# A change to a kernel

A Trainium2 kernel in raw Bass. Each change is traced through the code before it is run; then its result is given, and at the end why.

## The inputs

From the reference program:

~~~python
D_MODEL = 1024
BATCH = 1
SEQ = 256
DEPTH = 2
M_HEADS = 4
M_HEAD_DIM = 256
M_WIDTH = M_HEADS * M_HEAD_DIM
M_CHUNK = 128
CONV_WIDTH = 5
ATT_SLOTS = 8
ATT_HEAD_DIM = 64
ATT_PATTERNS = ((128, 1), (512, 4), (2048, 16))
N_PATTERNS = 3
ATT_HEADS = ATT_SLOTS * N_PATTERNS
ATT_WIDTH = ATT_HEADS * ATT_HEAD_DIM
ATT_OUT = ATT_SLOTS * ATT_HEAD_DIM
D_FF = -(-8 * D_MODEL // (3 * 256)) * 256
DN_ALPHA = (2 * DEPTH) ** 0.25
DN_BETA = (8 * DEPTH) ** -0.25
LN_EPS = 1e-5
NEG = -1e30
IN_SECTIONS = (2 * M_WIDTH, M_WIDTH, M_WIDTH, 4 * M_HEADS, 3 * ATT_WIDTH, 2 * D_MODEL)
N_IN = sum(IN_SECTIONS)
CTX_LEN = 256
GRID_W = 64
N_MIXERS = 4
MLP_HIDDEN = 4 * D_MODEL
N_MOD = 6
NORM_EPS = 1e-6
NEG_INF = -1e30
ATTN_HEADS = 16
ATTN_KV_HEADS = 4
ATTN_GROUP = ATTN_HEADS // ATTN_KV_HEADS
HEAD_DIM = D_MODEL // ATTN_HEADS
WINDOW = 128
ATTN_BLOCK = 128
ROPE_BASE = 10000.0
ROPE_AXIS_DIM = HEAD_DIM // 2
ROPE_FREQS = ROPE_AXIS_DIM // 2
GLA_HEADS = 4
GLA_VAL_DIM = D_MODEL
def setup_inputs(seed=0):
    out = dict(first_inputs(seed))
    for name, value in second_inputs(seed + 1).items():
        if name != "x":
            out[name + "_2"] = value
    return out
def setup_inputs(seed=0):
    import zlib
    import numpy as np
    out = dict(_drawn_inputs(seed))
    spreads = {}
    factors = {'conv_w': 5.326,
     'conv_b': 58.199,
     'gn_w': 8.0,
     'b_ada': 5.21,
     'g_pre_mix_2': 4.575,
     'g_post_mix_2': 6.206,
     'g_pre_mlp_2': 6.005,
     'g_post_mlp_2': 6.824,
     'attn_sink_2': 8.0,
     'gla_gate_bias_2': 3.632,
     'gla_g_norm_2': 40.021}
    for name, (base, spread) in spreads.items():
        noise = np.random.default_rng([zlib.crc32(name.encode()), seed]).standard_normal(out[name].shape)
        drawn = base * np.exp(spread * noise) if base else spread * noise
        out[name] = jnp.asarray(drawn.astype(out[name].dtype))
    for name, factor in factors.items():
        out[name] = (out[name] * factor).astype(out[name].dtype)
    return out
~~~

## The kernel

This version passes the check below. Parts that the changes do not touch are left out, as marked.

~~~python
import concourse.bass as bass
import concourse.mybir as mybir
import numpy as np
from contextlib import ExitStack
F32 = mybir.dt.float32
ALU = mybir.AluOpType
ACT = mybir.ActivationFunctionType
AX = mybir.AxisListType
P = 128
D = 1024
KD = D // P
T = 256
NT = T // P
DEPTH = 2
# ... lines 15 to 19 left out
M_HEADS, M_DIM = 4, 256
# ... lines 21 to 24 left out
A_WIDTH = NPAT * SLOTS * A_DIM
# ... lines 26 to 30 left out
COL_GATE = COL_O + M_WIDTH
COL_A = COL_GATE + 4 * M_HEADS
COL_GB = COL_A + 3 * A_WIDTH
RES = 2
SLOPES = np.exp2(-8.0 * np.arange(1, NPAT * SLOTS + 1, dtype=np.float32) / (NPAT * SLOTS)).astype(np.float32).reshape(NPAT, SLOTS)
RING = 7
# ... lines 37 to 39 left out
KH = KD // 2
# ... lines 41 to 82 left out
def half_panels():
    return [(l, w, k0 + h, half_of(k), c0, cols) for l, w, k0, k, c0, cols in PANELS for h in range(0, k, half_of(k))]
# ... lines 85 to 133 left out
    at, out = 0, {}
# ... lines 135 to 140 left out
M, ARENA = memory([("RING", RING * KH * PW), ("ADAW", ADA_SLOTS * 2 * CK), ("CROW", 3 * CK),
                   ("SMALL", SMALL2), ("CST", max(NCST, 2 * P + 3 * KH * T)),
                   ("ADAC", 6 * KD), ("ADACX", 6 * KD), ("COLS", 3 * KD), ("GROW", 2 * D),
                   ("H", NT * D), ("PAR", NPAR),
                   ("STAT", 32), ("GATE", 288), ("UT", KD * T), ("QK", 16 * T), ("SIG", KD * T), ("AQ", 12 * T),
                   ("AK", 12 * T), ("VM", NT * M_WIDTH), ("VA", NT * A_WIDTH), ("WORK", 12 * T)])
# ... lines 147 to 151 left out
STAGES = [*(f"layer {l}" for l in range(DEPTH)), "attn", "gla"]
def minis(n):
    return [(h, s) for h in range(M_HEADS) for s, lag in ((3, 5), (2, 4), (1, 3), (0, 1)) if n == 2 * h + lag]
# ... lines 155 to 158 left out
class Progress:
# ... lines 160 to 167 left out
    def drained(self, key):
        if key is None:
            return self.step()
        self.marks[Progress.phase, "drainer", key] = self.engine
        return self.step(key + " drained")
    def at(self, name):
        return self.marks.get((Progress.phase, self.engine, name), 1)
# ... lines 175 to 180 left out
    def of(self, phase, name):
        return self.marks.get((phase, self.engine, name), 1)
def program(nc, a, out, marks):
    with ExitStack() as ctx:
        def sem(name):
            return ctx.enter_context(nc.semaphore(name))
        arena = ctx.enter_context(nc.sbuf_tensor("arena", [P, ARENA], F32))
        banks = [ctx.enter_context(nc.psum_tensor(f"bank{i}", [P, 512], F32)) for i in range(8)]
        pe_of, act_of, dve_of = ({s: sem(f"{e}_done {s}") for s in STAGES} for e in ("pe", "act", "dve"))
        rows1_in, rows2_in = sem("rows1_in"), sem("rows2_in")
        panel_in = [sem(f"panel{i}_in") for i in range(RING)]
        panels_free = sem("panels_free")
        ada_in = [sem(f"ada{i}_in") for i in range(ADA_SLOTS)]
        start_in = [sem(f"start{ft}_in") for ft in range(KD)]
        ada_free = sem("ada_free")
        cst_in, out_done = sem("cst_in"), sem("out_done")
# ... lines 197 to 202 stand in the diff
        small_in, par2_in = sem("small_in"), sem("par2_in")
        row_out, row_in = sem("row_out"), sem("row_in")
        decay_out, decay_in = sem("decay_out"), sem("decay_in")
        gate_rows = nc.dram_tensor("gate_rows", (len(GATE_ROWS), D), F32).ap()
        decay_rows = nc.dram_tensor("decay_rows", (DEPTH, 4 * PW), F32).ap()
        PE, AC, DV = (Progress(n, marks) for n in ("pe", "act", "dve"))
        def area(start, *shape):
            n = int(np.prod(shape))
            v = arena[:, start:start + n]
            if len(shape) == 1:
                return v
            names = "abcd"[:len(shape)]
            return v.rearrange(f"p ({' '.join(names)}) -> p {' '.join(names)}", **dict(zip(names, shape)))
        ring = area(M["RING"], RING, KH, PW)
# ... lines 217 to 227 left out
        grow = area(M["GROW"], 2, D)
# ... lines 229 to 239 left out
        UT = area(M["UT"], KD, T)
        QK = area(M["QK"], 16, T)
        SIG = area(M["SIG"], KD, T)
        AQ = area(M["AQ"], 12, T)
        AK = area(M["AK"], 12, T)
# ... lines 245 to 247 left out
        VA = area(M["VA"], NT, A_WIDTH)
# ... lines 249 to 253 left out
        def by_residue(x):
            return x.rearrange("p (m r) -> p r m", r=RES)
        def in_classes(x):
            return x.rearrange("p (r m) -> p r m", r=RES)
# ... lines 258 to 319 left out
        g1 = G0 + 11264
# ... lines 321 to 329 left out
        gv_sums = {i: area(at, KH, T) for i, at in ((5, G0 + 1024), (6, G0 + 8192), (7, g1 + 2816), (4, g1 + 3840))}
# ... lines 331 to 338 left out
        def start_panel(q):
# ... lines 340 to 342 left out
            return area(M["QK"] + (n - 1) * 2 * CK if n < 6 else M["VA"] + (n - 6) * 2 * CK, 2, CK)
        def slot(n, k, cols):
            if cols == WIDE:
                return ring[:, n % RING, :, :].rearrange("p a b -> p (a b)").unsqueeze(1)
            return ring[:, n % RING, :k, :cols]
        def half_source(job, q):
            return a["w_ada"][job, q * HP:q * HP + HP, :].rearrange("(c p) k -> p c k", p=P)
        def settled(engine, stage):
            engine.wait_ge(pe_of[stage], PE.of(stage, "end"))
            engine.wait_ge(act_of[stage], AC.of(stage, "end"))
            engine.wait_ge(dve_of[stage], DV.of(stage, "end"))
        def combos(stage, nh):
            return [area(M["CST"] + 2 * P + KH * nh * i, KH, nh) for i in range(3)]
# ... lines 356 to 361 stand in the diff
        down_k = [half_of(min(KD, FFT - KD * kg)) for kg in range(3)]
        down_sum = area(M["SIG"], KH, 2 * P)
        down_at = {5: M["SIG"] + 1024, 6: M["SIG"] + 1536, 4: M["VA"] + 2048, 7: M["VA"] + 2560}
        down_out = area(M2["UT2"], KD, 2 * T)
        up_x = [UT[:, KH * j:KH * j + KH, P * n:P * n + P] for j in range(2) for n in range(2)]
        up_sums = {i: area(M["QK"] + KH * P * j, KH, P) for j, i in enumerate((5, 6, 7, 4))}
        UP = [(name, p) for p in range(5) for name in ("W1", "W3")]
        spare_sum = area(M["SIG"] + 1024, KH, 2 * P)
# ... lines 370 to 404 left out
        def tile(key):
            return banks[marks.get((Progress.phase, "bank", key), 0)]
        block = ctx.enter_context(nc.Block())
        @block.tensor
        def _(pe):
            st = {"next": 0, "tenant": {}, "held": set(), "panel": 0, "free": 0}
            def open_tile(key, b=None):
                if b is None:
                    b = st["next"]
                    while b in st["held"]:
                        b = (b + 1) % 8
                    st["next"] = (b + 1) % 8
                if b in st["tenant"]:
                    drained(*st["tenant"][b])
                st["tenant"][b] = key, Progress.phase
                marks[Progress.phase, "bank", key] = b
                return banks[b]
            def mm(out, lhsT, rhs, start=True, stop=True, done=None, t=False):
                if t:
                    ins = nc.tensor.transpose(out, lhsT, rhs)
                else:
                    ins = nc.tensor.matmul(out, lhsT, rhs, start=start, stop=stop)
                if done:
                    ins.then_inc(pe_done, PE.step(done + " full"))
                elif st["free"]:
                    ins.then_inc(panels_free, st["free"])
                    st["free"] = 0
            def panel(k=KD):
                w = []
                for h in range(0, k, half_of(k)):
                    n = st["panel"]
                    st["panel"] += 1
                    pe.wait_ge(panel_in[n % RING], 16 * (n // RING + 1))
                    w += [ring[:, n % RING, i, :] for i in range(half_of(k))]
                return w
            def wide():
                n = st["panel"]
                st["panel"] += 1
                pe.wait_ge(panel_in[n % RING], 16 * (n // RING + 1))
# ... lines 444 to 446 left out
            def drained(key, stage=None):
                stage = stage or Progress.phase
                who = marks.get((stage, "drainer", key))
                if who == "act":
                    pe.wait_ge(act_of[stage], AC.of(stage, key + " drained"))
                if who == "dve":
                    pe.wait_ge(dve_of[stage], DV.of(stage, key + " drained"))
            def feature_tiles(key, w, n, x, k=KD, cols=0):
                ps = open_tile(key)
                for j in range(2):
                    for i in range(k):
                        mm(ps[:, j * T:j * T + T], w[i][:, cols + (2 * n + j) * P:cols + (2 * n + j + 1) * P], x[:, i, :],
                           start=(i == 0), stop=(i == k - 1), done=key if j == 1 and i == k - 1 else None)
# ... lines 460 to 490 left out
            def pe_mini(h, s):
                if s == 0:
                    pe.wait_ge(act_done, AC.at("silu 7"))
                    ps = open_tile(f"S {h}")
                    for tt in range(NT):
                        for i in range(2):
                            mm(ps[:, tt * T:tt * T + T], QK[:, 2 * h + i, tt * P:tt * P + P], QK[:, 8 + 2 * h + i, :],
                               start=(i == 0), stop=(i == 1), done=f"S {h}" if tt and i else None)
                elif s == 1:
                    pe.wait_ge(dve_done, DV.at(f"P {h}"))
                    ps = open_tile(f"PTT {h}")
                    for j in range(4):
                        mm(ps[:, j * P:j * P + P], Pm[:, j % 2, (j // 2) * P:(j // 2) * P + P], ident, t=True,
                           done=f"PTT {h}" if j == 3 else None)
                elif s == 2:
                    pe.wait_ge(act_done, AC.at(f"PTT {h} drained"))
                    if h == 0:
                        for n in range(4):
                            pe.wait_ge(act_done, AC.at(f"VM {n} drained"))
                    ps = open_tile(f"HV {h}")
                    for tt in range(NT):
                        for i in range(NT):
                            mm(ps[:, tt * T:tt * T + T], PTm[:, i, tt * P:tt * P + P], VM[:, i, h * M_DIM:(h + 1) * M_DIM],
                               start=(i == 0), stop=(i == 1), done=f"HV {h}" if tt and i else None)
                else:
                    pe.wait_ge(dve_done, DV.at(f"hn {h}"))
                    ps = open_tile(f"HT {h}")
                    for j in range(4):
                        mm(ps[:, j * P:j * P + P], hn[:, j % 2, (j // 2) * P:(j // 2) * P + P], ident, t=True,
                           done=f"HT {h}" if j == 3 else None)
            pe.sem_inc(panels_free, RING)
            pe.wait_ge(cst_in, 16)
            for l in range(DEPTH):
                PE.start(f"layer {l}")
                stage = f"layer {l}"
                pe_done, act_done, dve_done = pe_of[stage], act_of[stage], dve_of[stage]
                if l:
                    pe.wait_ge(dve_of[f"layer {l - 1}"], DV.of(f"layer {l - 1}", "ln2 0"))
                    tile_transposes("T", 0)
# ... lines 530 to 541 left out
                else:
# ... lines 543 to 548 left out
                    pe.wait_ge(dve_of[f"layer {l - 1}"], DV.of(f"layer {l - 1}", "ln2 1"))
                    tile_transposes("T", 1)
                for k in range(KD):
# ... lines 552 to 562 left out
                    for n in range(4):
                        if k == 0:
                            tiles[o_keys[n]] = open_tile(o_keys[n])
                        for j in range(2):
                            c = M_WIDTH + (2 * n + j) * P
                            mm(tiles[o_keys[n]][:, j * T:j * T + T], wides[k][:, c:c + P], UT[:, k, :],
# ... lines 569 to 577 left out
                for tt in range(NT):
                    for i in range(KD):
                        mm(ps[:, tt * 16:tt * 16 + 16], UT[:, i, tt * P:tt * P + P], w_gate[:, i, :],
                           start=(i == 0), stop=(i == KD - 1), done="G" if tt == 1 and i == KD - 1 else None)
                for p in range(4):
                    w = panel()
                    for n in range(2):
                        feature_tiles(f"QK {2 * p + n}", w, n, UT)
                        if p == 0 and n == 1:
# ... lines 587 to 590 left out
                            for j, terms in enumerate(jobs):
                                for i, (m, tt) in enumerate(terms):
                                    lastt = i == len(terms) - 1
# ... lines 594 to 606 stand in the diff
                    for i in range(KD):
                        x = UT[:, i, tt * P:tt * P + P]
                        if g:
                            x = by_residue(UT[:, i, :])[:, tt, :]
                        mm(ps[:, :PW], x, w[i][:, :PW], start=(i == 0), stop=(i == KD - 1),
# ... lines 612 to 619 stand in the diff
                        for g, (c0, c1, k0) in enumerate(((0, T, 0), (T, T + P, tt * P), (T + P, T + 2 * P, tt * P))):
                            for e in range(2):
                                rows = slice(A_DIM * e, A_DIM * e + A_DIM)
                                mm(tiles[e][:, c0:c1], AQ[rows, 4 * g + u, tt * P:tt * P + P],
                                   AK[rows, 4 * g + u, k0:k0 + c1 - c0], done=keys[e] if g == 2 else None)
# ... lines 625 to 634 left out
                def values(u):
                    if u == 0:
                        for j in range(6):
                            pe.wait_ge(act_done, AC.at(f"VA {j} drained"))
# ... lines 639 to 1053 left out
            def gv(p, i):
                a11, a12, a21, a22 = quarters(gv_panel(p))
# ... lines 1056 to 1190 left out
        def _(act):
            def func(out, x, f, **kw):
                return nc.scalar.activation(out, x, f, **kw)
            def drain(key, out, f=ACT.Copy):
                return nc.scalar.activation(out, tile(key)[:, :out.free_size()], f)
# ... lines 1196 to 1203 left out
            def row_to_dram(stage, key, cols, made_in=None):
                act.wait_ge(dve_of[made_in or stage], DV.of(made_in or stage, "next " + key if made_in else key))
                act.dma_start(gate_rows[GATE_ROWS.index((stage, key))].rearrange("(k p) -> p k", p=P), cols,
                              allow_slow_non_contiguous=True).then_inc(row_out, 16)
            def row_to_all(stage, key, x, last=None):
                act.wait_ge(row_out, rows_by(stage, last or key))
                act.dma_start(grow[:, x, :], gate_rows[GATE_ROWS.index((stage, key))].partition_broadcast(P)).then_inc(row_in, 16)
# ... lines 1211 to 1238 left out
            def act_mini(h, s):
                if s == 0:
                    act.wait_ge(dve_done, DV.at(f"negmax {h}"))
                    for j in range(4):
                        func(Am[:, j // 2, j % 2, :], Am[:, j // 2, j % 2, :], ACT.Exp, bias=small[:, 1, j:j + 1]).then_inc(
                            act_done, AC.step())
                    func(small[:, 3, :], small[:, 2, :], ACT.Exp, scale=-1.0).then_inc(act_done, AC.step(f"exp {h}"))
                elif s == 1:
                    if h:
                        act.wait_ge(pe_done, PE.at(f"HV {h - 1} full"))
                    act.wait_ge(pe_done, PE.at(f"PTT {h} full"))
                    drain(f"PTT {h}", PTm[:, :, :].rearrange("p a b -> p (a b)")).then_inc(
                        act_done, AC.drained(f"PTT {h}"))
                elif s == 2:
                    root(f"head {h}")
# ... lines 1254 to 1259 left out
            for l in range(DEPTH):
                AC.start(f"layer {l}")
                stage = f"layer {l}"
                pe_done, act_done, dve_done = pe_of[stage], act_of[stage], dve_of[stage]
                if l == 0:
# ... lines 1265 to 1267 left out
                    for i in range(1, 4):
                        act.wait_ge(pe_done, PE.at(f"T {i} full"))
                        drain(f"T {i}", UT[:, 2 * i:2 * i + 2, :].rearrange("p a b -> p (a b)")).then_inc(
# ... lines 1271 to 1275 left out
                else:
                    act.wait_ge(dve_of[f"layer {l - 1}"], DV.of(f"layer {l - 1}", "cols T"))
                    tile_modulated("T", 0, (0, 1))
                    act.wait_ge(dve_of[f"layer {l - 1}"], DV.of(f"layer {l - 1}", "ln2 1"))
                    tile_modulated("T", 1, (0,))
                for nj in range(8):
                    if nj < 4:
                        act.wait_ge(pe_done, PE.at(f"O {nj} full"))
                        drain(f"O {nj}", SIG[:, 2 * nj:2 * nj + 2, :].rearrange("p a b -> p (a b)"), ACT.Sigmoid).then_inc(
                            act_done, AC.drained(f"O {nj}"))
                    else:
# ... lines 1287 to 1290 left out
                        drain(f"VM {n}", VM[:, n % 2, PW * (n // 2):PW * (n // 2) + PW]).then_inc(
# ... lines 1292 to 1300 left out
                row_to_dram(stage, "g1", adac[:, 2, :])
                for n in range(8):
                    act.wait_ge(dve_done, DV.at(f"conv {n}"))
                    func(QK[:, 2 * n:2 * n + 2, :].rearrange("p a b -> p (a b)"),
                        cbuf[:, 2 * (n % 2):2 * (n % 2) + 2, :].rearrange("p a b -> p (a b)"), ACT.Silu).then_inc(
                        act_done, AC.step(f"silu {n}"))
                    if n == 2:
                        act.wait_ge(dve_done, DV.at("decays"))
# ... lines 1309 to 1332 stand in the diff
                        act_done, AC.drained(f"VA {n}"))
                def exponentials_of(u):
                    for n in (2 * u, 2 * u + 1):
# ... lines 1336 to 1340 left out
                def turned(u):
                    for n in (2 * u, 2 * u + 1):
                        if u:
                            act.wait_ge(pe_done, PE.at(f"AV {u - 1} full"))
                        for b in range(2):
                            act.wait_ge(pe_done, PE.at(f"PT {n} {b} full"))
                            drain(f"PT {n} {b}", PT[n % 2][:, 2 * b:2 * b + 2, :].rearrange("p a b -> p (a b)")).then_inc(
                                act_done, AC.drained(f"PT {n} {b}"))
                def values(u):
                    act.wait_ge(pe_done, PE.at(f"AV {u} full"))
                    ps = tile(f"AV {u}")
                    func(by_residue(OAT[:, u, :]), in_classes(ps[:, :T]), ACT.Copy).then_inc(
                        act_done, AC.drained(f"AV {u}"))
                def opened(b, n):
                    name = ("GA", "GB")[b]
                    act.wait_ge(pe_done, PE.at(f"{name} {n} full"))
# ... lines 1357 to 1362 stand in the diff
                turned(0)
                exponentials_of(1)
                va(3)
# ... lines 1366 to 1390 left out
                def first_up(name, p):
# ... lines 1392 to 1394 left out
                    func(up_blocks(name, p)[1, 2], tile(f"{name} {p} 1")[:, :2 * P].rearrange("p (a b) -> p a b", a=2),
                        ACT.Copy).then_inc(act_done, AC.drained(f"{name} {p} 1"))
# ... lines 1397 to 1421 left out
                drain("W1 10", sg[:, 2, :], ACT.Silu).then_inc(act_done, AC.drained("W1 10"))
                def first_product(p):
                    act.wait_ge(pe_done, PE.at(f"W2 {p} {2 - p} 2 full"))
                    func(down_block(p, 1, 2), tile(f"W2 {p} A")[:, :2 * P].rearrange("p (a b) -> p a b", a=2),
                        ACT.Copy).then_inc(act_done, AC.step(f"W2 {p} copied"))
                if l == DEPTH - 1:
                    act.wait_ge(dve_done, DV.at("W3 10 drained"))
                    act.wait_ge(params_in, 16 + 32 * DEPTH)
# ... lines 1430 to 1759 left out
        def _(dve):
# ... lines 1761 to 1879 left out
            def panel_sums(name, n, i, after, wsum=wsum):
                a11, a12, a21, a22 = quarters(n)
                made = POOL_PANELS.get((Progress.phase, name))
                if made is not None and i == 5:
                    return
                if made is not None and i == 6:
                    dve.wait_ge(mlp_sums_made, 2 * made + 2)
                if i == 5:
                    for m in (n, n + 1):
                        dve.wait_ge(panel_in[m % RING], 16 * (m // RING + 1))
                    if after:
                        dve.wait_ge(pe_done, PE.at(f"{after} full"))
                    tt_(wsum, a21, a22, ALU.add).then_inc(dve_done, DV.step(f"{name} w5"))
                    dve.wait_ge(dve_done, DV.count)
                    tt_(a21, a11, a21, ALU.subtract).then_inc(dve_done, DV.step(f"{name} w7"))
                elif i == 6:
                    dve.wait_ge(pe_done, PE.at(f"{after} full"))
                    tt_(a11, wsum, a11, ALU.subtract).then_inc(dve_done, DV.step(f"{name} w6"))
                else:
                    dve.wait_ge(pe_done, PE.at(f"{after} full"))
                    dve.wait_ge(dve_done, DV.count)
                    tt_(a12, a12, a11, ALU.subtract).then_inc(dve_done, DV.step(f"{name} w3"))
            def token_sums(name, x, tcomb, again, T7=None):
                (b11, b12, b21, b22), (T1, T2, T4) = x, tcomb
                dve.wait_ge(dve_done, DV.count)
                if again:
                    tt_(T2, b12, b11, ALU.add).then_inc(dve_done, DV.step(f"{name} x6"))
                    marks[Progress.phase, "dve", f"{name} x7"] = DV.count
                    dve.wait_ge(dve_done, DV.count)
                    tt_(T1, b22, T2, ALU.subtract).then_inc(dve_done, DV.step(f"{name} x5"))
                else:
                    tt_(T1, b12, b11, ALU.subtract).then_inc(dve_done, DV.step(f"{name} x5"))
                    dve.wait_ge(dve_done, DV.count)
                    tt_(T2, b22, T1, ALU.subtract).then_inc(dve_done, DV.step(f"{name} x6"))
                    tt_(b12 if T7 is None else T7, b22, b12, ALU.subtract).then_inc(dve_done, DV.step(f"{name} x7"))
                dve.wait_ge(dve_done, DV.count)
                tt_(T4, T2, b21, ALU.subtract).then_inc(dve_done, DV.step(f"{name} x4"))
            def first_sum(name, c, read):
                dve.wait_ge(act_done, AC.at(f"{name} 1 drained"))
                dve.wait_ge(pe_done, PE.at(f"{name} 2 full"))
                tt_(c[1, 1], c[1, 2], read(2), ALU.add).then_inc(dve_done, DV.drained(f"{name} 2"))
                marks[Progress.phase, "dve", f"{name} c11"] = DV.count
            def product_sums(name, c, read):
                dve.wait_ge(pe_done, PE.at(f"{name} 6 full"))
                dve.wait_ge(dve_done, DV.count)
                tt_(c[1, 2], c[1, 2], read(6), ALU.add).then_inc(dve_done, DV.drained(f"{name} 6"))
                dve.wait_ge(dve_done, DV.count)
                dve.wait_ge(pe_done, PE.at(f"{name} 7 full"))
                tt_(c[2, 2], c[1, 2], read(7), ALU.add).then_inc(dve_done, DV.drained(f"{name} 7"))
                dve.wait_ge(dve_done, DV.count)
                dve.wait_ge(pe_done, PE.at(f"{name} 4 full"))
                tt_(c[2, 1], c[2, 2], read(4), ALU.subtract).then_inc(dve_done, DV.drained(f"{name} 4"))
                marks[Progress.phase, "dve", f"{name} c21"] = DV.count
                yield
                dve.wait_ge(pe_done, PE.at(f"{name} 5 full"))
                tt_(c[1, 2], c[1, 2], read(5), ALU.add).then_inc(dve_done, DV.step())
                tt_(c[2, 2], c[2, 2], read(5), ALU.add).then_inc(dve_done, DV.drained(f"{name} 5"))
                marks[Progress.phase, "dve", f"{name} c22"] = DV.count
                yield
                dve.wait_ge(pe_done, PE.at(f"{name} 3 full"))
                dve.wait_ge(dve_done, DV.count)
                tt_(c[1, 2], c[1, 2], read(3), ALU.add).then_inc(dve_done, DV.drained(f"{name} 3"))
                marks[Progress.phase, "dve", f"{name} c12"] = DV.count
# ... lines 1943 to 1973 left out
            def down_sums(p, kg, i):
                n = first_of[l, "w2"] + 2 * (3 * p + kg)
                name = f"W2 {p} {kg}"
                a11, a12, a21, a22 = quarters(n, down_k[kg])
                s1 = down_sum[:, :down_k[kg]]
                if i == 5:
                    for m in (n, n + 1):
                        dve.wait_ge(panel_in[m % RING], 16 * (m // RING + 1))
                    if (p, kg) != (0, 0):
                        dve.wait_ge(pe_done, PE.at(f"W2 {p} {kg - 1} 5 full" if kg else f"W2 0 2 5 full"))
                    tt_(s1, a21, a22, ALU.add).then_inc(dve_done, DV.step(f"{name} w5"))
                    dve.wait_ge(dve_done, DV.count)
                    tt_(a21, a11, a21, ALU.subtract).then_inc(dve_done, DV.step(f"{name} w7"))
                elif i == 6:
                    dve.wait_ge(pe_done, PE.at(f"{name} 1 full"))
                    tt_(a11, s1, a11, ALU.subtract).then_inc(dve_done, DV.step(f"{name} w6"))
                else:
                    dve.wait_ge(pe_done, PE.at(f"{name} 2 full"))
                    dve.wait_ge(dve_done, DV.count)
                    tt_(a12, a12, a11, ALU.subtract).then_inc(dve_done, DV.step(f"{name} w3"))
            def down_token_sums(p, kg):
# ... lines 1995 to 1997 left out
                if p:
# ... lines 1999 to 2001 left out
                    tt_(sums[5], b22, sums[6], ALU.subtract).then_inc(dve_done, DV.step(f"{name} x5"))
                else:
                    tt_(sums[5], b12, b11, ALU.subtract).then_inc(dve_done, DV.step(f"{name} x5"))
                    dve.wait_ge(dve_done, DV.count)
                    tt_(sums[6], b22, sums[5], ALU.subtract).then_inc(dve_done, DV.step(f"{name} x6"))
                    tt_(sums[7], b22, b12, ALU.subtract).then_inc(dve_done, DV.step(f"{name} x7"))
                dve.wait_ge(dve_done, DV.count)
                tt_(sums[4], sums[6], b21, ALU.subtract).then_inc(dve_done, DV.step(f"{name} x4"))
# ... lines 2010 to 2018 left out
            def down_products(p):
# ... lines 2020 to 2027 left out
                tt_(c[1, 1], c[1, 2], read(2), ALU.add).then_inc(dve_done, DV.drained(f"W2 {p} A"))
# ... lines 2029 to 2032 left out
                tt_(c[2, 1], c[2, 2], read(4), ALU.subtract).then_inc(dve_done, DV.step())
# ... lines 2034 to 2037 left out
            def down_gained(p, tt):
                z = down_out[:, 4 * p:4 * p + 4, tt * P:tt * P + P]
                x = H[:, tt, PW * p:PW * p + PW].rearrange("p (a b) -> p a b", a=4)
                g = grow[:, 1, PW * p:PW * p + PW].rearrange("p (a b) -> p a b", a=4)
                dve.wait_ge(dve_done, DV.count)
                tt_(z, z, g, ALU.mult).then_inc(dve_done, DV.step())
# ... lines 2044 to 2051 stand in the diff
                    dve.wait_ge(dve_done, DV.count)
                    V.reduce_max(small[:, 0, :].rearrange("p (d t) -> p d t", d=2), Am[:, :, :, :], AX.X).then_inc(
                        dve_done, DV.step())
                    dve.wait_ge(dve_done, DV.count)
                    tt_(small[:, 2, :].rearrange("p (d t) -> p d t", d=2), small[:, 0, :].rearrange("p (d t) -> p d t", d=2),
# ... lines 2057 to 2062 stand in the diff
                    for j in range(4):
                        stt(Am[:, j // 2, j % 2, :], ps[:, (j % 2) * T:(j % 2) * T + T], M_DIM ** -0.5,
                            Am[:, j // 2, j % 2, :], ALU.mult, ALU.mult, accum_out=small[:, 4, j:j + 1]).then_inc(
                            dve_done, DV.drained(f"S {h}" if j == 3 else None))
# ... lines 2067 to 2139 left out
            def normalise_affine(name, tt):
# ... lines 2141 to 2145 left out
                if tt == 0:
                    dve.wait_ge(prev_in, 16 * DEPTH)
                stt(H[:, tt, :], H[:, tt, :], mv[:, tt, 0:1], rows[:, 0, :], ALU.subtract, ALU.mult).then_inc(
# ... lines 2149 to 2162 left out
            for l in range(DEPTH):
                DV.start(f"layer {l}")
                stage = f"layer {l}"
                pe_done, act_done, dve_done = pe_of[stage], act_of[stage], dve_of[stage]
                turns = list(ADA_LATER)
                if l == 0:
# ... lines 2169 to 2175 left out
                    for ft in range(KD):
# ... lines 2177 to 2185 left out
                        if ft >= 2:
                            dve.wait_ge(act_done, AC.at(f"T {ft // 2} drained"))
                            dve.wait_ge(dve_done, DV.count)
                            ts(UT[:, ft, :], UT[:, ft, :], colA[:, ft:ft + 1], colB[:, ft:ft + 1], ALU.mult,
                               ALU.add).then_inc(dve_done, DV.step(f"mod {ft}"))
                else:
                    tile_modulated("T", 1, (1,))
                    dve.wait_ge(prev_in, l * 16)
                    affine("T")
                for q in turns[:ADA_EARLY[l]]:
                    ada_turn(q, [("ada", 0)])
# ... lines 2197 to 2202 stand in the diff
                    tt_(gz[:, tt, :], ps[:, tt * 16:tt * 16 + 16], bg_row, ALU.add).then_inc(
                        dve_done, DV.drained("G" if tt else None))
                dve.wait_ge(dve_done, DV.count)
# ... lines 2206 to 2208 left out
                stt(gw[:, 3, :], z, 0.0, gw[:, 2, :], ALU.min, ALU.subtract).then_inc(dve_done, DV.step("lf"))
                for n in range(8):
                    dve.wait_ge(pe_done, PE.at(f"QK {n} full"))
                    ps = tile(f"QK {n}")
                    if n >= 2:
                        dve.wait_ge(act_done, AC.at(f"silu {n - 2}"))
# ... lines 2215 to 2229 left out
                    if n == 1:
                        dve.wait_ge(pe_done, PE.at("CS full"))
                        ps = tile("CS")
                        for d in range(2):
                            cs = ps[:, d * 32:d * 32 + 32].rearrange("p (t g) -> p t g", t=NT)[:, :, 8 * d + 4:8 * d + 8]
                            tt_(aB[:, 0, d, :, :], gz[:, :, 8 * d:8 * d + 4], cs, ALU.subtract).then_inc(dve_done, DV.step())
# ... lines 2236 to 2239 left out
                if l == 0:
                    for i in (1, 2):
                        dve.wait_ge(act_done, AC.at(f"sigmoid {i}"))
# ... lines 2243 to 2252 stand in the diff
                        if u:
                            dve.wait_ge(pe_done, PE.at(f"PT {n - 2} 1 full"))
                        x = SC[n % 2]
# ... lines 2256 to 2272 left out
                beside = iter([(q, [("ada", 0)]) for q in ADA_TAIL] +
                              [(q, [("next", 0)] if l + 1 < DEPTH else [("next", 1), ("nextx", 2)]) for q in ADA_NEXT])
                def beside_mix(n):
                    for _ in range(n):
# ... lines 2277 to 2301 left out
                dve.wait_ge(row_in, rows_by(stage, "g1"))
# ... lines 2303 to 2373 left out
            def post(tag, at, tiles_, rows_used, rows_sem, n, after=None, evict=None, z=None, by_tile=False):
                gp, _, tmp, _ = norm_places(at)
# ... lines 2376 to 2421 left out
            def fast_mlp(tag, l, nh, between, post):
# ... lines 2423 to 2442 left out
                for at, (p, kg) in enumerate(steps):
# ... lines 2444 to 2459 left out
                    if (p, kg) == (1, 2 if nh == T else 3):
                        tiles_, rows_used, sem_, count, _ = post
# ... lines 2462 to 2476 left out
                tiles_, rows_used, _, _, after = post
# ... lines 2478 to 2737 left out
            dve.wait_ge(row_in, rows_by("gla", "g1"))
# ... lines 2739 to 2751 left out
        def _(sp):
# ... lines 2753 to 2756 left out
            for n, (l, w, k0, k, c0, cols) in enumerate(half_panels()):
# ... lines 2758 to 2763 left out
                sp.dma_start(slot(n, k, cols), src).then_inc(panel_in[n % RING], 16)
                if n == RING - 1:
                    sp.dma_start(cst[:, 4 * P:], a["consts"][:, 4 * P:]).then_inc(masks_in, 16)
                    sp.dma_start(area(M["SMALL"], SMALL2), a["small"]).then_inc(small_in, 16)
            for tt in range(NT):
                sp.wait_ge(dve_of["gla"], DV.of("gla", f"mlp out x {tt}"))
# ... lines 2770 to 2772 left out
        def _(pool):
# ... lines 2774 to 2776 left out
            jobs = [(l if q in ADA_LATER else l + 1, q) for l in range(DEPTH + 1) for q in ADA_LATER + ADA_NEXT]
            def weight_sums(l, at):
                n = first_of[l, "w1"] + 2 * at
                a11, a12, a21, a22 = quarters(n)
                for m in (n, n + 1):
                    pool.wait_ge(panel_in[m % RING], 16 * (m // RING + 1))
                if sum_before(at) is not None:
                    name, p = UP[sum_before(at)]
                    pool.wait_ge(pe_of[f"layer {l}"], PE.of(f"layer {l}", f"{name} {p} 5 full"))
                    pool.wait_ge(dve_of[f"layer {l}"], DV.of(f"layer {l}", f"{name} {p} w6"))
                else:
                    pool.wait_ge(dve_of[f"layer {l}"], DV.of(f"layer {l}", "y_m"))
                    pool.wait_ge(pe_of[f"layer {l}"], PE.of(f"layer {l}", "WA 3 full"))
# ... lines 2790 to 2795 stand in the diff
                    n = first_of[1, "w_mlp_in"] + 4 + 2 * at
                    a11, a12, a21, a22 = quarters(n)
                    for m in (n, n + 1):
                        pool.wait_ge(panel_in[m % RING], 16 * (m // RING + 1))
                    fifth = "mlp out 0 5" if before == "mlp out 0 3" else f"{before} 5"
                    pool.wait_ge(pe_of["gla"], PE.of("gla", f"{fifth} full"))
                    pool.wait_ge(dve_of["gla"], DV.of("gla", f"{before} w6"))
                    nc.gpsimd.tensor_tensor(wsum, a21, a22, ALU.add).then_inc(mlp_sums_made, 1)
                    pool.wait_ge(mlp_sums_made, 2 * at + 1)
                    nc.gpsimd.tensor_tensor(a21, a11, a21, ALU.subtract).then_inc(mlp_sums_made, 1)
            def value_sums(p):
                a11, a12, a21, a22 = quarters(gv_panel(p))
                for m in range(gv_panel(p), gv_panel(p) + 2):
                    pool.wait_ge(panel_in[m % RING], 16 * (m // RING + 1))
                if p:
                    pool.wait_ge(pe_of["gla"], PE.of("gla", "GV 0 5 full"))
                    pool.wait_ge(dve_of["gla"], DV.of("gla", "GV 0 w6"))
                else:
                    pool.wait_ge(pe_of["attn"], PE.of("attn", "end"))
                    pool.wait_ge(dve_of["attn"], DV.of("attn", "end"))
                nc.gpsimd.tensor_tensor(wsum, a21, a22, ALU.add).then_inc(gv_sums_made, 1)
# ... lines 2817 to 2822 stand in the diff
                    for at in range(len(UP)):
                        weight_sums(0, at)
                if 48 <= n < 54:
# ... lines 2826 to 2830 left out
def host_layout(inputs):
# ... lines 2832 to 2835 left out
    w_in = f["w_in"]
    one, zero = np.ones(D, np.float32), np.zeros(D, np.float32)
    params, prev = [], [(one, zero)]
    for l in range(DEPTH):
        prev.append((f["ln2_g"][l], f["ln2_b"][l]))
    for l in range(DEPTH):
        params.append(np.concatenate([
# ... lines 2843 to 2845 left out
            np.moveaxis(w_in[l][:, COL_GATE:COL_A].reshape(KD, P, 16), 0, 1).reshape(P, -1),
# ... lines 2847 to 2887 left out
    for _ in range(2):
# ... lines 2889 to 2894 left out
~~~

## The check

Each version is built for the chip and then run in the instruction-level simulator with its race detector on. The run must end, and the outputs must be finite and agree with the reference within bounds. A version can fail by a data race, a semaphore race, a deadlock, NaN or inf, wrong values, a read of memory that it has not written, or a refusal by the build. The simulator fills memory that was never written with NaN and refuses most reads of bytes that still belong to an earlier tile.

## Change 1, to the kernel above

~~~diff
--- before.py
+++ after.py
@@ -197,6 +197,7 @@
         x_in = [sem(f"x{tt}_in") for tt in range(NT)]
         c_in = [sem(f"c{i}_in") for i in range(2)]
         up_sums_made, gv_sums_made = sem("up_sums_made"), sem("gv_sums_made")
+        aqk_sums_made = sem("aqk_sums_made")
         mlp_sums_made = sem("mlp_sums_made")
         masks_in, first_free = sem("masks_in"), sem("first_free")
         params_in, prev_in, ranks_in = sem("params_in"), sem("prev_in"), sem("ranks_in")
@@ -356,6 +357,23 @@
         wsum = area(M["CROW"], KH, 2 * P)
         first_of = {(l, w): min(n for n, j in enumerate(half_panels()) if j[:2] == (l, w))
                     for l in range(2) for w in ("w_mlp_in", "w_mlp_out", "w1", "w2", "w_gla") if l == 0 or w != "w_gla"}
+        aqk_first = {l: min(n for n, j in enumerate(half_panels()) if j[:2] == (l, "w_in") and j[4] == COL_A) for l in range(DEPTH)}
+        aqk_sum = area(M["VA"] + 2048, KH, 2 * P)
+        aqk_tokens = {i: area(M["GROW"] + KH * P * j, KH, P) for j, i in enumerate((5, 6, 7, 4))}
+        def aqk_made(l, p, i):
+            return 2 * (6 * l + p) + (1 if i == 5 else 2)
+        def aqk_blocks(p):
+            x = (AQ if p < 3 else AK)[:, 4 * (p % 3):4 * (p % 3) + 4, :]
+            if p == 3:
+                return {(i, m): x[:, 2 * i - 2:2 * i, P * (m - 1):P * m] for i in (1, 2) for m in (1, 2)}
+            x = x.rearrange("p a (r s) -> p a r s", r=RES)
+            s = P // RES
+            return {(i, m): x[:, 2 * i - 2:2 * i, :, s * (m - 1):s * m] for i in (1, 2) for m in (1, 2)}
+        def aqk_tile(p, i):
+            ps = tile(f"AQ {p} {i}")[:, :2 * P]
+            if p == 3:
+                return ps.rearrange("p (a b) -> p a b", a=2)
+            return ps.rearrange("p (a s r) -> p a r s", a=2, r=RES)
         def quarters(n, kh=KH):
             a, b = ring[:, n % RING, :kh], ring[:, (n + 1) % RING, :kh]
             return a[:, :, :2 * P], b[:, :, :2 * P], a[:, :, 2 * P:], b[:, :, 2 * P:]
@@ -594,13 +612,33 @@
                                     mm(ps[:, j * 16:j * 16 + 16], m, lf[:, tt, :], start=(i == 0), stop=lastt,
                                        done="CS" if j == 3 and lastt else None)
                     release(w)
+                def aqk(p, i):
+                    q = quarters(aqk_first[l] + 2 * p)
+                    w, x = {1: (q[0], up_x[0]), 2: (q[1], up_x[2]), 4: (q[3], aqk_tokens[4]), 5: (aqk_sum, aqk_tokens[5]),
+                            7: (q[2], aqk_tokens[7]), 6: (q[0], aqk_tokens[6]), 3: (q[1], up_x[3])}[i]
+                    key = f"AQ {p} {i}"
+                    ps = open_tile(key)
+                    if i in (4, 5, 6, 7):
+                        pe.wait_ge(dve_done, DV.at(f"A x{i}"))
+                    if i in (5, 7):
+                        pe.wait_ge(aqk_sums_made, aqk_made(l, p, i))
+                    if i in (6, 3):
+                        pe.wait_ge(dve_done, DV.at(f"AQ {p} w{i}"))
+                    for e in range(2):
+                        for k in range(KH):
+                            mm(ps[:, e * P:e * P + P], w[:, k, e * P:e * P + P], x[:, k, :], start=(k == 0), stop=(k == KH - 1),
+                               done=key if e and k == KH - 1 else None)
                 for p in range(6):
                     w = panel()
-                    for n in range(2):
-                        feature_tiles(f"AQK {2 * p + n}", w, n, UT)
-                        for h, s in minis(2 * p + n):
-                            pe_mini(h, s)
+                    for i in (1, 2, 4, 5):
+                        aqk(p, i)
+                    for h, s in minis(2 * p):
+                        pe_mini(h, s)
+                    for i in (7, 6, 3):
+                        aqk(p, i)
                     release(w)
+                    for h, s in minis(2 * p + 1):
+                        pe_mini(h, s)
                 def va(j, w):
                     g, tt = j // 2, j % 2
                     ps = open_tile(f"VA {j}")
@@ -612,8 +650,7 @@
                            done=f"VA {j}" if i == KD - 1 else None)
                 def scores(u):
                     if u == 0:
-                        for n in range(6, 12):
-                            pe.wait_ge(act_done, AC.at(f"AQK {n} drained"))
+                        pe.wait_ge(dve_done, DV.at("AQ 5 c12"))
                     for tt in range(NT):
                         keys = [f"SC {2 * u + e} {tt}" for e in range(2)]
                         tiles = [open_tile(k) for k in keys]
@@ -1309,24 +1346,20 @@
                         act.dma_start(decay_rows[l].rearrange("(c p) -> p c", p=P), decay_cols,
                                       allow_slow_non_contiguous=True).then_inc(decay_out, 16)
                     if n == 4:
-                        row_to_all(stage, "g1", 0)
                         act.wait_ge(decay_out, 16 * (l + 1))
                         act.dma_start(DR.rearrange("p h s -> p (h s)"), decay_rows[l].partition_broadcast(P)).then_inc(decay_in, 16)
-                for n in range(12):
-                    x, m = (AQ, n) if n < 6 else (AK, n - 6)
-                    if n == 6 and l == 0:
+                for p in range(6):
+                    if p == 3 and l == 0:
                         act.wait_ge(dve_done, DV.at("conds"))
-                    act.wait_ge(pe_done, PE.at(f"AQK {n} full"))
-                    ps = tile(f"AQK {n}")
-                    if n in (6, 7):
-                        drain(f"AQK {n}", x[:, 2 * m:2 * m + 2, :].rearrange("p a b -> p (a b)")).then_inc(
-                            act_done, AC.drained(f"AQK {n}"))
-                    else:
-                        for e in range(2):
-                            func(in_classes(x[:, 2 * m + e, :]), by_residue(ps[:, e * T:e * T + T]), ACT.Copy).then_inc(
-                                act_done, AC.drained(f"AQK {n}" if e else None))
-                    for h, s in minis(n):
-                        act_mini(h, s)
+                    act.wait_ge(pe_done, PE.at(f"AQ {p} 1 full"))
+                    c, ps = aqk_blocks(p)[1, 2], aqk_tile(p, 1)
+                    for e in range(2):
+                        func(c[:, e], ps[:, e], ACT.Copy).then_inc(act_done, AC.drained(f"AQ {p} 1" if e else None))
+                    if p < M_HEADS:
+                        act_mini(p, 0)
+                    for h, s in minis(2 * p) + minis(2 * p + 1):
+                        if s:
+                            act_mini(h, s)
                 def va(n):
                     act.wait_ge(pe_done, PE.at(f"VA {n} full"))
                     drain(f"VA {n}", VA[:, n % 2, PW * (n // 2):PW * (n // 2) + PW]).then_inc(
@@ -1357,6 +1390,7 @@
                     drain(f"{name} {n}", sg[:, 2 * (n % 2) + b, :], ACT.Sigmoid).then_inc(
                         act_done, AC.drained(f"{name} {n}"))
                 va(0)
+                row_to_all(stage, "g1", 0)
                 exponentials_of(0)
                 va(1)
                 va(2)
@@ -2044,8 +2078,13 @@
                 dve.wait_ge(dve_done, DV.count)
                 stt(x, x, ALPHA, z, ALU.mult, ALU.add).then_inc(dve_done, DV.step())
                 dve.wait_ge(dve_done, DV.count)
-            def dve_mini(h, s):
-                if s == 0:
+            def decay_weights(h):
+                if h == 0:
+                    dve.wait_ge(act_done, AC.at("silu 7"))
+                    dve.wait_ge(decay_in, 16 * (l + 1))
+                else:
+                    dve.wait_ge(dve_done, DV.at(f"S {h - 1} drained"))
+                if True:
                     dve.wait_ge(dve_done, DV.count)
                     row = DR[:, h, :].rearrange("p (d s) -> p d s", d=2).unsqueeze(2).to_broadcast([P, 2, NT, T])
                     tt_(Am[:, :, :, :], row, masks[:, :, :, :], ALU.add).then_inc(dve_done, DV.step())
@@ -2057,6 +2096,8 @@
                         aB[:, 1, :, :, h], ALU.add).then_inc(
                         dve_done, DV.step())
                     ts(small[:, 1, :], small[:, 0, :], -1.0, None, ALU.mult).then_inc(dve_done, DV.step(f"negmax {h}"))
+            def dve_mini(h, s):
+                if s == 0:
                     dve.wait_ge(pe_done, PE.at(f"S {h} full"))
                     ps = tile(f"S {h}")
                     dve.wait_ge(act_done, AC.at(f"exp {h}"))
@@ -2197,6 +2238,8 @@
                     if q == 11:
                         gate("g1")
                 turns = turns[ADA_EARLY[l]:]
+                dve.wait_ge(act_done, AC.at("T 1 0 drained" if l else "T 0 drained"))
+                token_sums("A", up_x, [aqk_tokens[i] for i in (5, 6, 4)], False, aqk_tokens[7])
                 dve.wait_ge(pe_done, PE.at("G full"))
                 ps = tile("G")
                 for tt in range(NT):
@@ -2243,10 +2286,19 @@
                         tt_(crow[:, i, :D], crow[:, i, :D], csig[i], ALU.mult).then_inc(
                             dve_done, DV.step("conds" if i == 2 else None))
                     dve.wait_ge(masks_in, 16)
-                dve.wait_ge(act_done, AC.at("silu 7"))
-                dve.wait_ge(decay_in, 16 * (l + 1))
-                for n in range(12):
-                    for h, s in minis(n):
+                for p in range(6):
+                    key = f"AQ {p}"
+                    dve.wait_ge(aqk_sums_made, aqk_made(l, p, 7))
+                    panel_sums(key, aqk_first[l] + 2 * p, 6, f"{key} 1", aqk_sum)
+                    panel_sums(key, aqk_first[l] + 2 * p, 3, f"{key} 2")
+                    first_sum(key, aqk_blocks(p), lambda i: aqk_tile(p, i))
+                    if p < M_HEADS:
+                        decay_weights(p)
+                    for h, s in minis(2 * p):
+                        dve_mini(h, s)
+                    for _ in product_sums(key, aqk_blocks(p), lambda i: aqk_tile(p, i)):
+                        pass
+                    for h, s in minis(2 * p + 1):
                         dve_mini(h, s)
                 for u in range(SLOTS // 2):
                     for n in (2 * u, 2 * u + 1):
@@ -2790,6 +2842,19 @@
                 nc.gpsimd.tensor_tensor(up_sum(at), a21, a22, ALU.add).then_inc(up_sums_made, 1)
                 pool.wait_ge(up_sums_made, made(l, at, 5))
                 nc.gpsimd.tensor_tensor(a21, a11, a21, ALU.subtract).then_inc(up_sums_made, 1)
+            def aqk_sums(l, p):
+                n = aqk_first[l] + 2 * p
+                a11, a12, a21, a22 = quarters(n)
+                for m in (n, n + 1):
+                    pool.wait_ge(panel_in[m % RING], 16 * (m // RING + 1))
+                if p:
+                    pool.wait_ge(pe_of[f"layer {l}"], PE.of(f"layer {l}", f"AQ {p - 1} 5 full"))
+                    pool.wait_ge(dve_of[f"layer {l}"], DV.of(f"layer {l}", f"AQ {p - 1} w6"))
+                else:
+                    pool.wait_ge(dve_of[f"layer {l}"], DV.of(f"layer {l}", "A x4"))
+                nc.gpsimd.tensor_tensor(aqk_sum, a21, a22, ALU.add).then_inc(aqk_sums_made, 1)
+                pool.wait_ge(aqk_sums_made, aqk_made(l, p, 5))
+                nc.gpsimd.tensor_tensor(a21, a11, a21, ALU.subtract).then_inc(aqk_sums_made, 1)
             def mlp_sums():
                 names = [f"mlp in {p}" for p in range(1, MLP // PW)] + [f"mlp out {p} {kg}" for p in range(2) for kg in range(4)]
                 for at, (before, name) in enumerate(zip(names, names[1:])):
@@ -2817,6 +2882,11 @@
                 pool.wait_ge(gv_sums_made, 2 * p + 1)
                 nc.gpsimd.tensor_tensor(a21, a11, a21, ALU.subtract).then_inc(gv_sums_made, 1)
             for n, (job, q) in enumerate(jobs + [(DEPTH + 1, q) for q in ADA_LATER]):
+                if n in (13, 37):
+                    aqk_sums(n // 24, 0)
+                if n in (14, 38):
+                    for p in range(1, 6):
+                        aqk_sums(n // 24, p)
                 if n in (74, 78):
                     value_sums((n - 74) // 4)
                 if n == 26:
~~~

### Trace

1. The hunks, in order:
- `aqk_sums_made`: a new semaphore.
- Views: `aqk_sum` at VA+2048 (1024 floats), `aqk_tokens` over GROW (4 × 512), `aqk_blocks`, `aqk_tile`, `aqk_made`.
- PE: twelve `AQK n` tiles become seven products `AQ p i` for each of six panels, `release(w)` moves before the odd minis, and `scores` waits on `AQ 5 c12`.
- ACT: `row_to_all(stage, "g1", 0)` moves after `va(0)`. ACT drains product 1 only, and `act_mini(p, 0)` moves forward.
- DVE: `decay_weights` is split from `dve_mini`; `token_sums` and the product sums are added.
- Pool: `aqk_sums` at n = 13, 14, 37, 38.

2. Are the algebra and indices right? `quarters` gives a11, a12, a21, a22, and `up_x` is b11, b12, b21, b22. Products: 1 = a11·b11, 2 = a12·b21, 5 = (a21+a22)(b12−b11), 7 = (a11−a21)(b22−b12), 6 = (a21+a22−a11)(b22−b12+b11), 4 = a22(T2−b21), 3 = (a12−S2)b22. Sums: c11 = P1+P2; c12 = P1+P6, then c22 = c12+P7, c21 = c22−P4, then +P5 to both, then +P3 to c12. That is Winograd's form. The values agree in exact arithmetic.

3. Does the layout match the old drains? For p≠3 the tile splits local token 2s+r into `a r s`, and block m takes s in 64(m−1)..64m of each class, shape [128,2,2,64]. Token 128(m−1)+2s+r lands at r·128+64(m−1)+s, which equals `in_classes`/`by_residue`. p=3 covers the old n=6,7 plainly. Three free dims on a DVE operand also occur in `tt_(Am[:, :, :, :], row, masks...)`. ACT goes one `e` at a time. All operands are legal: Pool touches SBUF only.

4. Weight buffers, p=0. Pool waits for both panels and `A x4`, writes `aqk_sum` (count 1), waits 1, writes a21 (count 2). PE product 5 waits 1, product 7 waits 2. DVE waits 2, then `AQ 0 1 full`, and overwrites a11, which Pool has finished reading. `w3` waits `AQ 0 2 full` before overwriting a12, and waits on `w6`. For p=1, Pool waits `AQ 0 5 full` and `AQ 0 w6`, the two readers of `aqk_sum`. The last panel of layer 1 reaches 2(6+5)+2 = 24, matching 24 increments. No early reuse.

5. Does `aqk_sum` hit VA data? VA is 3072 floats, so the sum is VA[:,1,512:1536], written by `VA 3` and `VA 5`. PE issues these after all AQ products, and product 6 waited for `AQ 5 w6`. Earlier tenants are start panels and `down_at`. Pool waits for `A x4`, behind DVE's earlier work. The start-panel consumers are not printed, but the modulation of UT needs their result before x4.

6. Does the g1 row overwrite tokens? grow[:,0] is tokens 5 and 6. The DMA follows ACT's wait for `VA 0 full`; matmuls complete in program order per the Trainium skill's tensor page, so every AQ read is over. grow[:,1] was last read on DVE before this layer. The g2 row's issue is in omitted lines; no printed line puts it inside the AQ loop.

7. Token sources: DVE waits `T 1 0 drained` or `T 0 drained`, and `token_sums` waits `DV.count` for its own modulation. `T7` is passed, so b12 in UT is not overwritten. PE waits `A x{i}` before each token operand.

8. Do the three engines deadlock over minis? For p, PE does 1,2,4,5, HV p−2, 7,6,3, HT p−2, PTT p−1, S p. ACT does drain 1, exp p, root p−2, PTT p−1. DVE does w6, w3, c11, negmax p, HV p−2, products, head p−2, then S p. Exp p needs only negmax p, which DVE makes before waiting on products. PTT p−2 was drained in ACT's previous trip, so HV p−2 can run. HT p−2 comes after PE product 3, which is all DVE's products need. No cycle.

9. Banks, middle trip: 11 opens. HT, PTT and S take the banks of products 1, 2 and 4. Products 1 and 2 are drained early, and 4 is drained by `product_sums`, which needs no later PE tile. Next trip, product 1 takes 5's bank, 2 takes HV's, 4 takes 7's, 5 takes 6's, HV takes 3's, 7 takes HT's, 6 takes PTT's, 3 takes S's. Every drain lies in the previous trip. Each reuse goes through `drained`.

10. Does advancing decays damage Am or small? Head h's weights are now written before s2 and s3 of head h−2 and s1 of h−1. `S {h - 1} drained` plus `DV.count` covers all issued DVE use from head h−1's s0, including P. ACT's exp waits on `negmax h`. If an omitted stage body used Am as scratch this would matter; lines 2067–2139 are left out. The head-0 waits for `silu 7` and `decay_in` are kept, and `conds` still guards AK at p=3.

11. Does Pool block needed `ada` loads? At n=13 it waits for `A x4`, and at n=14 for AQ progress, which comes after the QK loop. QK-loop turns, if any, lie in omitted lines. Twelve turns before AQ (q 8 to 19) need jobs 0..11, and 0..12 are already issued. This fits the existing gate at n=26 after 24 jobs per layer; 37 and 38 are the same offset. Not provable here, but consistent.

12. Is `release(w)` too early? The increment rides a later non-final matmul. PE has already waited for w6, w3 and Pool's counts before products 6, 3 and 7, so all writers and readers of the panels are finished.

13. Ranking: no certain fault appears. The riskiest new accesses are the tokens in GROW, closed by ACT's wait for `VA 0 full`, and the Pool waits at n=14, which rest on omitted turn counts. The forecast is a pass, with residual risk in hidden scratch use and Pool ordering.

Verdict before the run: it passes the check (chance of passing: 77 in 100).

### Result

The version passed the check.

## Why change 1 passed

A near version failed with a data race:

~~~text
RaceCondition: Single-core race (core 0)
READ(arena) without proper synchronization with prior op WRITE(arena) which is Activation instruction #7, but this READ is only synchronized with Activation instructions through #6.
Prior Instruction I-8626 : ACT Activation wait:S[dve_done layer 0]>=20 out=[dt.float32@arena_set+29734:[[52366, 128], [1, 256]]] in=[dt.float32@bank0_set:[[512, 128], [1, 256]], dt.float32@arena_set+25022:[[52366, 128], [1, 1]], dt.float32@arena_set+25014:[[52366, 128], [1, 1]], 0] func=ActivationFunctionType.Identity  update:S[act_done layer 0]++1
[cut]
~~~

From that version to this one:

~~~diff
--- before.py
+++ after.py
@@ -2083,4 +2083,6 @@
                     dve.wait_ge(act_done, AC.at("silu 7"))
                     dve.wait_ge(decay_in, 16 * (l + 1))
+                else:
+                    dve.wait_ge(dve_done, DV.at(f"S {h - 1} drained"))
                 if True:
                     dve.wait_ge(dve_done, DV.count)
@@ -2237,4 +2239,5 @@
                         gate("g1")
                 turns = turns[ADA_EARLY[l]:]
+                dve.wait_ge(act_done, AC.at("T 1 0 drained" if l else "T 0 drained"))
                 token_sums("A", up_x, [aqk_tokens[i] for i in (5, 6, 4)], False, aqk_tokens[7])
                 dve.wait_ge(pe_done, PE.at("G full"))
~~~

The most fragile point is the new `token_sums("A", up_x, ...)`. It makes DVE read all eight feature tiles of UT. In layer 0 the printed DVE loop modulates only `ft >= 2` and waits only for `T 1` to `T 3` drained. Tiles 0 and 1 are likely written by ACT itself, in lines left out. The wait on `DV.count` inside `token_sums` orders DVE's own writes only.

The near version lacked `dve.wait_ge(act_done, AC.at("T 1 0 drained" if l else "T 0 drained"))`. Its message names the write: an ACT `Identity` from bank0, 256 wide, with two [128, 1] operands, Activation instruction #7, while the reader was synchronized only through #6. The message does not print the reading instruction; it is likely the first token sum. The added wait covers that ACT write. In layer 1 the same line covers ACT's `tile_modulated("T", 1, (0,))`, and a later count also covers its earlier `tile_modulated("T", 0, (0, 1))`.

The other added wait, on `S {h - 1} drained`, does not explain this race: `dve.wait_ge(dve_done, DV.count)` follows at once and already covers it. The deciding rule comes from code and message: a cross-engine read must be synchronized through the writer's instruction, here by a wait reaching the writer's count. Before this change, the printed DVE lines here did not read all of UT; PE's own waits for UT are left out.

The trace in hindsight. Step 7 decided it by naming the ACT waits and `DV.count` ahead of the token sums, though it did not say which UT tiles ACT writes. Recounted: 24 Pool increments match 24; VA holds 3072 floats; 11 opens shift the banks by three, giving exactly the pairings of step 9. The wait credited in step 10 is redundant beside `DV.count`. Steps 5, 6, 10 and 11 lean partly on left-out lines, and "Twelve turns before AQ" in step 11 is a guess. The pass settles, for the simulator, the doubts about Pool order and scratch use of Am; the chip was not run.

To carry over. When a new vector instruction reads a whole buffer whose slices two engines fill, list the writer of each slice and check for a wait that reaches the other engine's last write; a wait on the reader's own count does not cover it.
